# A change to a kernel

A Trainium2 kernel in raw Bass. Each change is traced through the code before it is run; then its result is given, and at the end why.

## The inputs

From the reference program:

~~~python
D_MODEL = 1024
BATCH = 1
SEQ = 512
DEPTH = 1
CHUNK = 64
EPS = 1e-6
POOL_WINDOWS = (2, 4, 8, 16)
POOL_WIDTH = D_MODEL
POOL_GROUP = POOL_WIDTH // len(POOL_WINDOWS)
LRU_WIDTH = D_MODEL
LRU_BLOCKS = 16
LRU_BLOCK = LRU_WIDTH // LRU_BLOCKS
CONV_WIDTH = 4
LRU_C = 8.0
SB_HEADS = 8
SB_HEAD_DIM = 128
SB_WIDTH = SB_HEADS * SB_HEAD_DIM
Q_BLOCK = 128
N_BRANCH = 3
IN_COLS = POOL_WIDTH + LRU_WIDTH + 3 * SB_WIDTH + N_BRANCH * D_MODEL
D_FF = ((8 * D_MODEL + 3 * 256 - 1) // (3 * 256)) * 256
DEPTH_2 = 2
ROPE_THETA = 10000.0
NORM_EPS = 1e-6
F32 = jnp.float32
SSM_HEAD_DIM = 64
SSM_HEADS = D_MODEL // SSM_HEAD_DIM
SSM_INNER = SSM_HEADS * SSM_HEAD_DIM
SSM_STATE = 128
SSM_GROUPS = 2
SSM_CONV_CH = SSM_INNER + 2 * SSM_GROUPS * SSM_STATE
DIFF_HEAD_DIM = 64
DIFF_HEADS = D_MODEL // (2 * DIFF_HEAD_DIM)
DIFF_WIDTH = DIFF_HEADS * 2 * DIFF_HEAD_DIM
EVEN_SIZES = (SSM_INNER, SSM_CONV_CH, SSM_HEADS, DIFF_WIDTH, DIFF_WIDTH, DIFF_WIDTH)
S5_WIDTH = D_MODEL // 2
def setup_inputs(seed=0):
    out = dict(first_inputs(seed))
    for name, value in second_inputs(seed + 1).items():
        if name != "x":
            out[name + "_2"] = value
    return out
def setup_inputs(seed=0):
    import zlib
    import numpy as np
    out = dict(_drawn_inputs(seed))
    spreads = {}
    factors = {'norm_mix': 2.905,
     'b_gate': 8.0,
     'b_rg': 8.0,
     'b_ig': 8.0,
     'q_norm': 8.0,
     'k_norm': 8.0,
     'norm_ffn': 3.538,
     'norm_mix_2': 6.0,
     'ev_conv_b_2': 21.839,
     'ev_d_skip_2': 200.0,
     'ev_gate_norm_2': 32.447,
     'ev_subln_2': 36.679,
     'od_lam_re_2': 64.0,
     'od_lam_im_2': 42.28,
     'od_log_step_2': 49.848,
     'od_b_re_2': 60.496,
     'od_b_im_2': 56.696,
     'od_c_re_2': 59.36,
     'od_c_im_2': 57.288,
     'od_d_skip_2': 49.288,
     'od_b_glu_2': 200.0,
     'od_q_norm_2': 47.436,
     'od_kv_norm_2': 47.797,
     'norm_ffn_2': 7.887,
     'norm_final_2': 191.746}
    for name, (base, spread) in spreads.items():
        noise = np.random.default_rng([zlib.crc32(name.encode()), seed]).standard_normal(out[name].shape)
        drawn = base * np.exp(spread * noise) if base else spread * noise
        out[name] = jnp.asarray(drawn.astype(out[name].dtype))
    for name, factor in factors.items():
        out[name] = (out[name] * factor).astype(out[name].dtype)
    return out
~~~

## The kernel

This version passes the check below. Parts that the changes do not touch are left out, as marked.

~~~python
from contextlib import ExitStack
from itertools import chain
import numpy as np
import concourse.bass as bass
from concourse import mybir
F32 = mybir.dt.float32
F32R = mybir.dt.float32r
I32 = mybir.dt.int32
ALU = mybir.AluOpType
ACT = mybir.ActivationFunctionType
AX = mybir.AxisListType
P = 128
S = 512
D = 1024
KT = D // P
ST = S // P
FF = 2816
FT = FF // P
# ... lines 19 to 22 left out
NS = 5
SLOT = 1024
# ... lines 25 to 51 left out
    tiles_of("qk_a") + tiles_of("v_a") + tiles_of("qk_b") + tiles_of("v_b")
# ... lines 53 to 63 left out
PARTS = {}
USE = {}
PSIZE, PSTART = [], []
# ... lines 67 to 77 left out
    PARTS[_name, _t] = _parts
    USE[_name, _t] = []
# ... lines 80 to 83 left out
PANELS, WEIGHT_FLOATS = len(PSIZE), _at
# ... lines 85 to 120 left out
NC_ = _at
# ... lines 122 to 127 left out
NM = _at
# ... lines 129 to 163 left out
NORMS = [("mix", 8, D), ("ffn1", 8, D), ("mix2", 8, D), ("gate", 8, D), ("ffn2", 8, D), ("mix3", 8, D),
         ("cq", 3, 384), ("ckv", 2, 256), ("ffn3", 8, D), ("final", 8, D)]
NORM, SQ_BASE, ADD_BASE = {}, {}, {}
_at = 0
for _i, (_name, _n, _w) in enumerate(NORMS):
    NORM[_name], SQ_BASE[_name], ADD_BASE[_name] = _i, _at, _at - _i
    _at += _n
BROAD = ("ffn1", "ffn2", "ffn3")
COLS = {n: i for i, n in enumerate(n for n, _, _ in NORMS if n not in BROAD)}
H_BASE = {n: KT * i for i, n in enumerate(("mix", "ffn1", "mix2", "ffn2", "mix3", "ffn3"))}
X_BASE = {n: KT * i for i, n in enumerate(("out1", "down1", "out2b", "down2", "out3b", "down3"))}
class Link:
    def __init__(self, eng, sem):
        self.eng, self.sem, self.count = eng, sem, 0
# ... lines 178 to 181 left out
def run(fill, n):
    for _ in range(n):
        if next(fill, fill) is fill:
            return
def steps_done(items, pattern, steps):
    ends, at = [], 0
# ... lines 188 to 190 left out
    done, at = {}, 0
# ... lines 192 to 198 left out
def build(nc, xt, weights, vectors, late, consts, masks, w_gates, positions, out):
    ctx = ExitStack()
    with ctx:
        def sb(name, shape, dt=F32):
            return ctx.enter_context(nc.sbuf_tensor(name, shape, dt))
        def sem(name):
            return ctx.enter_context(nc.semaphore(name))
        X = sb("X", [P, KT, S])
        at_w = nc.sbuf_base
        w_raw = sb("w_raw", [P, NS, SLOT])
        w_lo = nc.alloc_sbuf_tensor_at("w_lo", [P, NS, SLOT], F32R, offset=at_w)
        w_hi = sb("w_hi", [P, NS, SLOT], F32R)
        V_ = sb("V_", [P, NV])
        C_ = sb("C_", [P, NC_])
        CR = sb("CR", [P, NM], F32R)
        T = sb("T", [P, 4, S])
        ACC = sb("ACC", [P, S])[:]
        SQ = sb("SQ", [P, S])[:]
# ... lines 217 to 219 left out
        RT = cols[:, 0:4]
        RT2 = cols[:, 4:8]
        ROOT = cols[:, 8:12]
        RTG = cols[:, 16:20]
        at_h = nc.sbuf_base
        H32 = sb("H32", [P, 2, KT, S])
        H = nc.alloc_sbuf_tensor_at("H", [P, 2, KT, S], F32R, offset=at_h)
# ... lines 227 to 230 left out
        ps = ctx.enter_context(nc.psum_tensor("ps", [P, 8, S], F32))
        def vec(name, i=0, n=1):
            at = VCOL[name][0] + i
            return V_[:, at:at + n]
        def con(name, rows=slice(0, P)):
            at, n = CCOL[name]
            return C_[rows, at:at + n]
# ... lines 238 to 248 left out
        def area(at, *shape):
            n = int(np.prod(shape))
            assert at + n <= ARENA, (at, n)
            return shaped(A[:, at:at + n], shape)
        def rounded(at, n=S):
# ... lines 254 to 259 left out
        HX = (lambda k: H[:, 0, k, :]), (lambda k: H[:, 1, k, :])
# ... lines 261 to 265 left out
        MASKS32 = area(12288, NM)
# ... lines 267 to 287 left out
        GU = parts_at(0, FT * S)
# ... lines 289 to 342 left out
        def h_tile(i):
            return H32[:, i // 8, i % 8, :]
# ... lines 345 to 352 left out
        SINES = [[T[:, 0, :], T[:, 1, :]], [T[:, 2, :], T[:, 3, :]], [h_tile(0), h_tile(1)], [h_tile(2), h_tile(3)]]
        S5X = [h_tile(6), h_tile(7)]
        S5G = [h_tile(8), h_tile(9)]
        S5H = [[h_tile(10 + 2 * i), h_tile(11 + 2 * i)] for i in range(2)]
        S5T = [h_tile(14), h_tile(15)]
        S5_BANKS = (4, 6)
        def score_banks(s):
            return ((4, 5), (2, 7))[s % 2]
        def probs_mla(pair, a):
            return H32[:, pair % 2, 4 * a:4 * a + 4, :]
        def lvec(name, i=0, n=1):
            at = LCOL[name][0] + i
            return LATE_[:, at:at + n]
        DTN = small[:, 64:128].rearrange("p (t h) -> p t h", t=ST)
        CN = small[:, 128:192].rearrange("p (t h) -> p t h", t=ST)
        s5 = small[:, 64:256].rearrange("p (a b) -> p a b", a=12)
        s_xin = [sem(f"x_loaded{i}") for i in range(4)]
        s_vec, s_con, s_msk, s_late, s_gw, s_pos = (sem("vectors_loaded"), sem("consts_loaded"), sem("masks_loaded"), sem("late_loaded"),
                                             sem("gate_w_loaded"), sem("positions_loaded"))
        w_loaded = [sem(f"w_loaded{i}") for i in range(NS)]
        w_hi_ready = [sem(f"w_hi_ready{i}") for i in range(NS)]
        w_ready = [sem(f"w_ready{i}") for i in range(NS)]
        gemm_done = sem("gemm_done")
        bank_free = [sem(f"bank_free{i}") for i in range(5)]
        v_own, a_own = sem("v_own"), sem("a_own")
        s_sq, s_sqadd, s_acc, s_ncol, s_root, s_rt, s_nspread = (
# ... lines 379 to 385 stand in the diff
            sem("head_sq_ready"), sem("head_sum_ready"), sem("head_mean_ready"), sem("head_rms_ready"),
            sem("head_reciprocal_ready"), sem("head_spread"), sem("qk_ready"))
        s_v, s_vhalf = sem("v_ready"), sem("v_half_summed")
        s_z, s_zf, s_l, s_sp, s_aft, s_aftf, s_arg, s_w, s_o, s_of = (
            sem("z_ready"), sem("z_read"), sem("ln_ready"), sem("keep_ready"), sem("after_ready"),
            sem("after_read"), sem("arg_ready"), sem("w_ready"), sem("o_ready"), sem("o_read"))
# ... lines 392 to 419 left out
            sem("b_spread"), sem("c_spread"), sem("taps_ready"), sem("direct_ready"), sem("states_ready"))
        s_yc = sem("y_s5_ready")
        s_turn, s_gelu, s_regrouped, s_gs = sem("turns_ready"), sem("gelu_ready"), sem("s5_regrouped"), sem("s5_copied")
# ... lines 423 to 428 stand in the diff
        FILL_A = [(tile, 8) for tile in tiles_of("qk_b")] + [item for t in range(2) for item in ((("v_b_half", t), 8), (("v_b", t), 8))]
        PATTERN_A = (6,) * 11 + (7, 7, 6, 5, 5)
        DONE_A = steps_done(FILL_A, PATTERN_A, 16)
# ... lines 432 to 453 left out
        def _(sp):
            def panel(p):
                if p >= NS:
                    sp.wait_ge(gemm_done, p - NS + 1)
                src = weights[PSTART[p]:PSTART[p] + P * PSIZE[p]].rearrange("(p c) -> p c", p=P)
                sp.dma_start(w_raw[:, p % NS, 0:PSIZE[p]], src).then_inc(w_loaded[p % NS], 16)
            def x_part(i):
                sp.dma_start(X[:, 2 * i:2 * i + 2, :],
                             xt[2 * P * i:2 * P * i + 2 * P, :].rearrange("(k p) s -> p k s", p=P)
                             ).then_inc(s_xin[i], 16)
            panel(0)
# ... lines 465 to 477 stand in the diff
            state = {"lo": 0}
            def lo_to(end):
                for p in range(state["lo"], min(end, PANELS)):
                    n = PSIZE[p] // 2
                    pool.wait_ge(w_hi_ready[p % NS], p // NS + 1)
                    for c in (slice(0, n), slice(n, 2 * n)):
                        sub = nc.gpsimd.tensor_tensor(w_lo[:, p % NS, c], w_raw[:, p % NS, c],
                                                      w_hi[:, p % NS, c].bitcast(F32), ALU.subtract)
                    sub.then_inc(w_ready[p % NS], 1)
                state["lo"] = max(state["lo"], end)
            lo_to(last_panel("down2") + 3)
            pool.wait_ge(gemm_done, last_panel("down2") + 1)
# ... lines 490 to 492 left out
            lo_to(PANELS)
        @block.tensor
        def _(pe):
            mm_ = nc.tensor.matmul
            def units(tile, x, arrive=None):
                (bank, use), = USE[tile]
                kt = PARTS[tile][-1][1] + PARTS[tile][-1][2]
                if use:
                    pe.wait_ge(bank_free[bank], use)
                for p, k0, n in PARTS[tile]:
                    pe.wait_ge(w_ready[p % NS], p // NS + 1)
                    for k in range(k0, k0 + n):
                        if arrive:
                            pe.wait_ge(arrive[0], arrive[1] + k + 1)
                        c = slice(P * (k - k0), P * (k - k0) + P)
                        wh, wl, xh, xl = w_hi[:, p % NS, c], w_lo[:, p % NS, c], r(x[0](k)), r(x[1](k))
                        mm_(ps[:, bank, :], r(wh), xh, start=(k == 0), stop=False)
                        mm_(ps[:, bank, :], r(wh), xl, start=False, stop=False)
                        mm = mm_(ps[:, bank, :], r(wl), xh, start=False, stop=(k == kt - 1))
                        if k == k0 + n - 1:
                            mm.then_inc(gemm_done, 1)
                        yield
            def token_units(tile, x):
                kt = PARTS[tile][-1][1] + PARTS[tile][-1][2]
                for q in range(ST):
                    bank, use = USE[tile][q // 2]
                    if q % 2 == 0 and use:
                        pe.wait_ge(bank_free[bank], use)
                    o = ps[:, USE[tile][q // 2][0], 256 * (q % 2):256 * (q % 2) + 256]
                    for p, k0, n in PARTS[tile]:
                        pe.wait_ge(w_ready[p % NS], p // NS + 1)
                        for k in range(k0, k0 + n):
                            c = slice(256 * (k - k0), 256 * (k - k0) + 256)
                            wh, wl = w_hi[:, p % NS, c], w_lo[:, p % NS, c]
                            xh, xl = r(x[0](k)[:, P * q:P * q + P]), r(x[1](k)[:, P * q:P * q + P])
                            mm_(o, xh, r(wh), start=(k == 0), stop=False)
                            mm_(o, xh, r(wl), start=False, stop=False)
                            mm = mm_(o, xl, r(wh), start=False, stop=(k == kt - 1))
                            if tile[0] == "v_b" and q == 1 and k == kt - 1:
                                mm.then_inc(s_vhalf, 1)
                            if q == ST - 1 and k == k0 + n - 1:
                                mm.then_inc(gemm_done, 1)
                            if k % 2:
                                yield
            def tile(name, t, x, arrive=None):
                for _ in units((name, t), x, arrive):
                    pass
# ... lines 540 to 545 stand in the diff
                    mm = mm_(ps[:, bank, b:b + 1], ACC[:, P * b:P * b + P], con("ones")[:, 0:1], start=True, stop=True)
                mm.then_inc(s_ncol, 1)
            def norm_sums(n):
                pe.wait_ge(s_acc, NORM[n] + 1)
                pe.wait_ge(s_rr, NORM[n])
                mm_(ps[:, 7, :], con("ones"), ACC, start=True, stop=True).then_inc(s_nspread, 1)
            def norm_spread(n, bank=7, rt=RT):
                pe.wait_ge(s_rt, COLS[n] + 1)
                if NORM[n]:
                    pe.wait_ge(s_rr, NORM[n])
                for b in range(ST):
                    mm = mm_(ps[:, bank, P * b:P * b + P], rt[:, b:b + 1].to_broadcast([P, P]), con("ident"),
                             start=True, stop=True)
                mm.then_inc(s_nspread, 1)
            def head_sums(g):
# ... lines 561 to 563 left out
                for q in range(4):
                    mm = mm_(ps[32 * q:32 * q + 32, 4, :], con("ones")[:, 0:32], SQH[4 * (g % 2) + q],
                             start=True, stop=True)
                mm.then_inc(s_hnmm, 1)
            def head_spread(i):
                pe.wait_ge(s_hnr, i // 4 + 1)
                if i % 8:
                    pe.wait_ge(s_qk, i)
                else:
                    pe.wait_ge(s_hnq, i // 4 + 2)
# ... lines 574 to 582 stand in the diff
                if t == 5:
                    norm_spread("mix")
                    head_sums(0)
            fill = token_units(("v_a", 0), HX)
            run(fill, 5)
            head_sums(1)
            run(fill, 16)
            pe.wait_ge(s_cr, 1)
            fill = token_units(("v_a", 1), HX)
            for i in range(8):
                run(fill, 2)
                head_spread(i)
            run(fill, 16)
            def logits(c):
                n, j = c // 4, 3 - c % 4
                if c < 2:
                    pe.wait_ge(bank_free[2 + c], uses_through(2 + c, "v_a"))
# ... lines 600 to 603 left out
                mm_(ps[:, 2 + c % 2, 0:P], mask("ident"), mask("neg_keep"), start=False, stop=True).then_inc(s_z, 1)
# ... lines 605 to 654 left out
            def mix_units(t):
                pe.wait_ge(s_p, 2 * (t // 2) + 2)
                return units(("pool_mix", t), (lambda k: POOLED[0](t // 2 * 2 + k), lambda k: POOLED[1](t // 2 * 2 + k)))
            def fill_b():
                for t in range(8):
                    yield from units(("pool_in", t), HX)
                for t in range(8):
                    yield from units(("lru_in", t), HX)
                    yield from mix_units(t)
            attend(1, fill_b(), PATTERN_B)
            def gated(i, x, ready, between=None):
                for j in range(4):
                    tile(f"gate{i}", 2 * j, HX)
                    tile(f"gate{i}", 2 * j + 1, HX)
# ... lines 669 to 688 left out
            together("out1", (0, 1), OM, (s_mg, 0))
            for t in range(2, 8):
                tile("out1", t, OM)
            def ffn(k):
                norm = f"ffn{k}"
                together(f"up{k}", (0, 1), HX, (s_h, H_BASE[norm]))
                norm_sums(norm)
# ... lines 696 to 702 stand in the diff
            norm_cols("mix2")
            tile("dt", 0, HX)
            norm_spread("mix2")
            def turn_dt():
                pe.wait_ge(s_dt0, 1)
                for st in range(ST):
                    mm = nc.tensor.transpose(ps[:, 5, 16 * st:16 * st + 16], DT_RAW[0:16, P * st:P * st + P],
                                             con("ident", slice(0, 16))[:, 0:16])
                mm.then_inc(s_dtt, 1)
            def decay_sums():
                pe.wait_ge(s_dta, 1)
                pe.wait_ge(s_rr, NORM["mix2"] + 1)
# ... lines 715 to 722 left out
            for t in range(2, 12):
                tile("xbc", t, HX)
# ... lines 725 to 728 left out
            def turn_x(t):
# ... lines 730 to 734 left out
                for st in range(ST):
                    mm = nc.tensor.transpose(ps[:, 6 + t % 2, P * st:P * st + P],
                                             XB[:, t, CONV_PAD + P * st:CONV_PAD + P * st + P], con("ident"))
# ... lines 738 to 756 left out
            def rotate(i):
# ... lines 758 to 761 left out
                mm_(ps[:, 2, :], con("rot64"), QD[p][:, n, :], start=True, stop=True).then_inc(s_rot, 1)
# ... lines 763 to 791 left out
            for b in (2, 3):
                pe.wait_ge(bank_free[b], uses_through(b, "z"))
            pe.wait_ge(s_xtf, KT)
# ... lines 795 to 829 left out
            def value_sums(head):
# ... lines 831 to 834 left out
                else:
                    pe.wait_ge(s_rr, NORM["gate"] + 1)
# ... lines 837 to 918 left out
                    mm = nc.tensor.transpose(ps[:, 5 - b % 2, P * q:P * q + P], BW[:, n // 16, n % 16, :], con("ident"))
                mm.then_inc(s_s5t, 1)
            def regroup_in(m):
                pe.wait_ge(s_od, 7 + m)
                if m == 1:
                    pe.wait_ge(s_rr, NORM["ckv"] + 1)
# ... lines 925 to 960 left out
            def outputs_of(s):
# ... lines 962 to 967 left out
                else:
                    pe.wait_ge(bank_free[2], uses_through(2, "od_in"))
# ... lines 970 to 976 left out
            def rotate_mla(i):
# ... lines 978 to 980 left out
                else:
                    pe.wait_ge(s_od, 6)
                    pe.wait_ge(bank_free[3], uses_through(3, "od_in"))
# ... lines 984 to 1058 left out
            def fill_mla():
# ... lines 1060 to 1063 left out
                for t in range(4):
                    yield from units(("glu", t), YG)
                pe.wait_ge(s_yc, 4)
                for t in range(8):
                    yield from units(("out3a", t), YC)
            fill = fill_mla()
            mla_scores(1)
            for s in range(16):
                pair, i = divmod(s, 4)
                n = MLA_FILL[s]
                run(fill, n // 2)
# ... lines 1075 to 1086 left out
                for a in range(2):
                    bank, at = turned_bank(s, a)
                    for kb in range(i + 1):
                        mm = nc.tensor.transpose(ps[:, bank, at + P * kb:at + P * kb + P],
                                                 T[:, 2 * (s % 2) + a, P * kb:P * kb + P], con("ident"))
# ... lines 1092 to 1096 left out
                run(fill, n - n // 2)
                if i == 0 and pair:
                    mla_values(pair - 1)
            run(fill, 1000)
            mla_values(3)
            together("out3b", (0, 1), YD, (s_ym, 0))
# ... lines 1103 to 1110 stand in the diff
            A_ = nc.scalar.activation
            state = {"hi": 0}
            def hi_to(end):
                for p in range(state["hi"], min(end, PANELS)):
                    act.wait_ge(w_loaded[p % NS], 16 * (p // NS + 1))
                    nc.scalar.copy(w_hi[:, p % NS, 0:PSIZE[p]], w_raw[:, p % NS, 0:PSIZE[p]]
                                   ).then_inc(w_hi_ready[p % NS], 1)
                state["hi"] = max(state["hi"], end)
            def finished(name, t):
                hi_to(last_panel(name, t) + 4)
                act.wait_ge(gemm_done, last_panel(name, t) + 1)
            def square(n, k, src):
                if k == 0:
                    A_(ACC, src, ACT.Square).then_inc(s_sq, 1)
                else:
                    if ADD_BASE[n] + k > 1:
                        act.wait_ge(s_sqadd, ADD_BASE[n] + k - 1)
                    A_(SQ, src, ACT.Square).then_inc(s_sq, 1)
            def root_all(n):
                act.wait_ge(s_nspread, NORM[n] + 1)
                A_(R, ps[:, 7, :], ACT.Sqrt, bias=con("eps"), scale=1.0 / D).then_inc(s_root, 1)
# ... lines 1132 to 1152 stand in the diff
            def copy_qk(half, t):
                name = ("qk_a", "qk_b")[half]
                i, (bank, _) = 8 * half + t, USE[name, t][0]
                if i >= 8:
                    act.wait_ge(s_hnmm, i // 4 - 1)
                A_(SQH[i % 8], ps[:, bank, :], ACT.Square).then_inc(s_hn, 1)
                nc.scalar.copy(QK[half][t], ps[:, bank, :]).then_inc(bank_free[bank], 1)
            def head_roots(g):
                act.wait_ge(s_hnq, g + 1)
                link(A_(HM[g % 2], HM[g % 2], ACT.Ln, bias=con("eps"), scale=1.0 / P))
                A_(HM[g % 2], HM[g % 2], ACT.Exp, scale=-0.5).then_inc(s_hnrms, 1)
            def copy_rows(tile, dst, ready, rms=True, rows=range(ST)):
                for q in rows:
                    bank = USE[tile][q // 2][0]
                    link(A_(dst(q), ps[:, bank, 256 * (q % 2):256 * (q % 2) + 256], ACT.Copy,
                            scale=RT[:, q:q + 1] if rms else 1.0))
                    if q % 2:
                        act.sem_inc(bank_free[bank], 1)
                if ready:
                    act.sem_inc(ready, 1)
            for t in range(8):
                finished("qk_a", t)
                copy_qk(0, t)
                if t == 3:
                    root("mix")
            nc.scalar.preload_act_table_set("natural_log_exp_and_others")
            hi_to(last_panel("v_a", 0) + 3)
            head_roots(0)
            head_roots(1)
            act.wait_ge(s_rt, 1)
# ... lines 1183 to 1185 left out
            def log_terms(c):
# ... lines 1187 to 1191 left out
                link(A_(t, t, ACT.Exp, scale=-1.0))
                A_(t, t, ACT.Ln, bias=1.0).then_inc(s_l, 1)
# ... lines 1194 to 1234 left out
            def gate_sigmoid(i, t):
# ... lines 1236 to 1238 left out
                A_(T[:, q, :], T[:, q, :], ACT.Sigmoid, bias=vec("b_gate", 8 * i + t)).then_inc(s_sig, 1)
                hi_to(last_panel(f"gate{i}", t) + 5)
            def lru_acts(j, ahead):
                pair = ((2 * j, 0), (2 * j + 1, 1))
                hi_to(ahead)
                for t, q in pair:
# ... lines 1245 to 1247 left out
                    link(A_(T[:, 2 + q, :], ps[:, 4 + 2 * q, :], ACT.Sigmoid, bias=vec("b_rg", t)))
                    act.sem_inc(s_rgact, 1)
                    act.wait_ge(s_rg, 2 * t + 2)
                    link(A_(U[:, t, PAD:], ps[:, 5 + 2 * q, :], ACT.Sigmoid, bias=vec("b_ig", t)))
                    act.sem_inc(s_rgact, 1)
                hi_to(ahead + 1)
                for t, q in pair:
                    link(A_(LT[q], T[:, 2 + q, :], ACT.Exp, scale=small[:, 32 + t:33 + t]))
                for t, q in pair:
                    link(A_(T[:, 2 + q, :], T[:, 2 + q, :], ACT.Tanh, scale=small[:, 16 + t:17 + t]))
                for t, q in pair:
                    A_(T[:, 2 + q, :], T[:, 2 + q, :], ACT.Sqrt, scale=-1.0).then_inc(s_lsq, 1)
            hi_to(last_panel("gate0", 0) + 4)
            lru_acts(0, last_panel("gate0", 0) + 4)
            for i in range(3):
                for j in range(4):
# ... lines 1264 to 1267 left out
                    hi_to(last_panel(f"gate{i}", 2 * j + 1) + 7)
            x_squares("out1", "ffn1")
            def ffn(k, after, beside=None):
                norm = f"ffn{k}"
                hi_to(last_panel(f"up{k}", 1) + 4)
                root_all(norm)
                hi_to(last_panel(f"up{k}", 1) + 5)
                for j in range(FT):
                    hi_to(last_panel(f"up{k}", 2 * j) + 4)
                    act.wait_ge(s_upg, FT * (k - 1) + j + 1)
                    A_(T[:, j % 2, :], T[:, j % 2, :], ACT.Silu).then_inc(s_silu, 1)
# ... lines 1279 to 1285 stand in the diff
            act.wait_ge(s_par, 1)
            link(A_(small[:, 60:62], small[:, 60:62], ACT.Exp))
            act.sem_inc(s_parx, 1)
            hi_to(last_panel("xbc", 1) + 4)
            root("mix2")
            hi_to(last_panel("dt") + 4)
            def dt_exponential():
                act.wait_ge(s_dtt, 1)
                link(A_(DT_E, ps[:, 5, 0:64], ACT.Abs))
                A_(DT_E, DT_E, ACT.Exp, scale=-1.0).then_inc(s_dt1, 1)
# ... lines 1296 to 1305 left out
            for t in range(12):
# ... lines 1307 to 1314 left out
                hi_to(last_panel("xbc", t) + 4)
                act.wait_ge(s_cv, t + 1)
                A_(XB[:, t, CONV_PAD:], T[:, t % 2, :], ACT.Silu).then_inc(s_xs, 1)
                hi_to(last_panel("xbc", t) + 5)
# ... lines 1319 to 1322 left out
            for t in range(8):
                hi_to(last_panel("z", t) + 4)
# ... lines 1325 to 1327 left out
                if t == 3:
                    act.wait_ge(s_ang, 1)
                    link(A_(SIN, ANG, ACT.Sin))
                    A_(COS, ANG, ACT.Sin, scale=0.5).then_inc(s_sin, 1)
# ... lines 1332 to 1335 left out
            def copy_dqkv(tile):
# ... lines 1337 to 1348 left out
                if name == f"dqk{p}":
                    bank = USE[tile][0][0]
                    link(nc.scalar.copy(QD[p][:, t, :], ps[:, bank, :]))
                    act.sem_inc(bank_free[bank], 1)
# ... lines 1353 to 1356 left out
            for s in range(32):
# ... lines 1358 to 1361 left out
                for a in range(2):
                    act.wait_ge(s_seg, 2 * s + a + 1)
                    A_(T[:, 2 * (s % 2) + a, 0:w], ps[:, 4 + a, 0:w], ACT.Exp,
                       bias=CN[:, i, 2 * pair + a:2 * pair + a + 1]).then_inc(s_e, 1)
# ... lines 1366 to 1375 left out
            def exponentials(c):
# ... lines 1377 to 1380 left out
                for a in range(2):
                    b = 50 + 4 * (c % 2) + a
                    link(A_(EX[:, 2 * (c % 2) + a, 0:w], ps[:, 4 + a, 0:w], ACT.Exp,
                            scale=0.125, bias=small[:, b:b + 1], accum_out=small[:, b + 2:b + 3]))
# ... lines 1385 to 1395 left out
            def head_root(head):
                act.wait_ge(s_os, head + 1)
                link(A_(cols[:, 12:16], ps[:, 7, 0:4], ACT.Ln, bias=con("eps"), scale=1.0 / P))
                A_(cols[:, 12:16], cols[:, 12:16], ACT.Exp, scale=-0.5).then_inc(s_or, 1)
# ... lines 1400 to 1432 left out
            act.dma_start(POSM.bitcast(I32), positions.to_broadcast([P, S])).then_inc(s_pos, 16)
            def sines(s):
# ... lines 1435 to 1439 left out
                A_(cs, cs, ACT.Identity, scale=-2.0, bias=con("ones")[:, 0:1]).then_inc(s_tabx, 1)
# ... lines 1441 to 1461 left out
            def turns(s):
                for t in range(4 * s, 4 * s + 4):
                    turn = A_(TURNS[s][:, CH * (t % 4):CH * (t % 4) + CH], lvec("time", 0, CH), ACT.Copy,
                              scale=s5[:, 2, t:t + 1])
# ... lines 1466 to 1500 left out
            A_(COSM, ANGM, ACT.Sin, scale=0.5).then_inc(s_sin, 1)
# ... lines 1502 to 1508 left out
            def latent(name, t):
# ... lines 1510 to 1513 left out
                act.sem_inc(bank_free[bank], 1)
# ... lines 1515 to 1522 left out
            def halve(m):
                act.wait_ge(s_regrouped, 4 + m + 1)
                A_(in_time(GS[:, m, :]), by_tap(ps[:, 3, :]), ACT.Copy, scale=0.5).then_inc(s_gs, 1)
# ... lines 1526 to 1528 left out
            act.wait_ge(gemm_done, last_panel("od_in") + 1)
# ... lines 1530 to 1545 left out
            def mla_exponentials(s):
# ... lines 1547 to 1550 left out
                for a in range(2):
                    b = 50 + 4 * (s % 2) + a
                    link(A_(T[:, 2 * (s % 2) + a, 0:w], ps[:, score_banks(s)[a], 0:w], ACT.Exp, scale=96.0 ** -0.5,
                            bias=small[:, b:b + 1], accum_out=small[:, b + 2:b + 3]))
                    act.sem_inc(s_ex, 1)
            def beside_mla(s):
                for name, t in DONE_MLA.get(s, []):
                    hi_to(last_panel(name, t) + 5)
# ... lines 1559 to 1562 left out
                    if name == "glu":
                        bank = USE[name, t][0][0]
# ... lines 1565 to 1567 left out
                        link(A_(SG[t % 2], ps[:, bank, :], ACT.Tanh, scale=0.5, bias=HALF_B[:, t:t + 1]))
                        act.sem_inc(bank_free[bank], 1)
# ... lines 1570 to 1586 left out
                    bank, at = turned_bank(s, a)
                    copied = nc.scalar.copy(probs_mla(pair, a)[:, 0:i + 1, P * i:P * i + P],
                                            ps[:, bank, at:at + P * i + P].rearrange("p (k q) -> p k q", q=P))
                copied.then_inc(s_pt, 1)
# ... lines 1591 to 1597 stand in the diff
            v = nc.vector
            def done(name, t):
                dve.wait_ge(gemm_done, last_panel(name, t) + 1)
            def bank_of(name, t):
                return USE[name, t][0][0]
            def split(dst, k, src, s):
                hi, lo = dst[0](k), dst[1](k)
                link(v.tensor_copy(hi, src))
                link(v.tensor_tensor(lo, src, hi.bitcast(F32), ALU.subtract))
                dve.sem_inc(s, 1)
            def scaled(dst, k, src, gain, s):
                hi, lo = dst[0](k), dst[1](k)
                link(v.tensor_scalar(hi, src, gain, None, ALU.mult))
                link(v.scalar_tensor_tensor(lo, src, gain, hi.bitcast(F32), ALU.mult, ALU.subtract))
                dve.sem_inc(s, 1)
            def add_square(n, k):
                dve.wait_ge(s_sq, SQ_BASE[n] + k + 1)
                link(v.tensor_tensor(ACC, ACC, SQ, ALU.add))
                dve.sem_inc(s_sqadd, 1)
                if k == NORMS[NORM[n]][1] - 1:
                    dve.sem_inc(s_acc, 1)
            def rms(n, rt=RT):
                dve.wait_ge(s_root, NORM[n] + 1)
                link(v.reciprocal(rt, ROOT))
                dve.sem_inc(s_rt, 1)
            def copy_rms(n, dst=R, bank=7):
                dve.wait_ge(s_nspread, NORM[n] + 1)
                link(v.tensor_copy(dst, ps[:, bank, :]))
                dve.sem_inc(s_rr, 1)
            def scaled_out(name, t, dst):
                done(name, t)
# ... lines 1629 to 1636 stand in the diff
                    dve.sem_inc(bank_free[bank], 1)
                    dve.sem_inc(s_x, 1)
                    if gain:
                        scaled(HX, t, X[:, t, :], vec(*gain(t)), s_h)
                    if t:
                        add_square(n, t)
            def log1p_steps(out_, e, t, t2):
                link(v.tensor_scalar(t, e, 2.0, None, ALU.add))
                link(v.reciprocal(t, t))
# ... lines 1646 to 1655 left out
            def log1p(out_, e, t, t2):
                for _ in log1p_steps(out_, e, t, t2):
                    pass
# ... lines 1659 to 1665 stand in the diff
            link(v.memset(U[:, :, 0:PAD], 0.0))
            dve.wait_ge(s_small, 1)
            log1p(small[:, 16:24], small[:, 8:16], small[:, 32:40], small[:, 40:48])
            link(v.tensor_scalar(small[:, 0:8], vec("lru_lambda", 0, 8), -1.0, 0.0, ALU.mult, ALU.max))
# ... lines 1670 to 1672 left out
            link(v.tensor_scalar(small[:, 24:25], vec("q_norm"), float(P) ** -0.5, None, ALU.mult))
            rms("mix")
            dve.wait_ge(s_msk, 16)
            link(v.tensor_copy(CR[:], MASKS32))
            dve.sem_inc(s_cr, 1)
            dve.wait_ge(s_con, 16)
            copy_rms("mix")
# ... lines 1680 to 1688 left out
            def scale_head(i):
                half, t = divmod(i, 8)
                dve.wait_ge(s_hnb, i + 1)
                gain = small[:, 24:25] if t < 4 else vec("k_norm")
                link(v.scalar_tensor_tensor(QK[half][t], QK[half][t], gain, ps[:, 4, :], ALU.mult, ALU.mult))
# ... lines 1694 to 1765 left out
            def mixed(t):
# ... lines 1767 to 1769 left out
                dve.sem_inc(bank_free[bank], 1)
# ... lines 1771 to 1807 left out
            def gate_product(i, t):
# ... lines 1809 to 1814 left out
                dve.sem_inc(bank_free[bank], 1)
# ... lines 1816 to 1819 left out
            for t in range(KT):
# ... lines 1821 to 1840 left out
            add_to_x("out1", "ffn1", lambda k: ("norm_ffn", k))
            def ffn(k, after, gain, beside=None):
                norm = f"ffn{k}"
                dve.wait_ge(s_root, NORM[norm] + 1)
                link(v.reciprocal(R, R))
                dve.sem_inc(s_rr, 1)
                for j in range(FT):
                    q = j % 2
                    scaled_out(f"up{k}", 2 * j, T[:, q, :])
                    dve.sem_inc(s_upg, 1)
                    scaled_out(f"up{k}", 2 * j + 1, T[:, 2 + q, :])
                    dve.wait_ge(s_silu, FT * (k - 1) + j + 1)
                    link(v.tensor_tensor(T[:, 2 + q, :], T[:, 2 + q, :], T[:, q, :], ALU.mult))
# ... lines 1854 to 1860 stand in the diff
                link(v.tensor_tensor(l0, l0, V_[:, at + 128 * i + 64:at + 128 * i + 128], ALU.mult))
                link(v.tensor_reduce(small[:, 60 + i:61 + i], l0, AX.X, ALU.add))
            dve.sem_inc(s_par, 1)
            ffn(1, "mix2", lambda k: ("norm_mix_2", k))
            dve.wait_ge(s_parx, 1)
            link(v.tensor_tensor(small[:, 62:63], small[:, 61:62], small[:, 60:61], ALU.subtract))
            link(v.tensor_scalar(small[:, 62:63], small[:, 62:63], -LAM_INIT, None, ALU.add))
            link(v.tensor_scalar(small[:, 63:64], vec("subln"), 1.0 - LAM_INIT, None, ALU.mult))
            rms("mix2")
            copy_rms("mix2")
            def conv_tile(t):
# ... lines 1872 to 1874 left out
                link(v.tensor_scalar(o, XB[:, t, CONV_PAD:], vec("ev_conv_w", 36 + t), vec("ev_conv_b", t),
                                     ALU.mult, ALU.add))
                for k in (2, 1, 0):
                    at = CONV_PAD - 3 + k
                    link(v.scalar_tensor_tensor(o, XB[:, t, at:at + S], vec("ev_conv_w", 12 * k + t), o,
# ... lines 1880 to 1882 left out
            dve.wait_ge(s_con, 16)
            link(v.tensor_copy(RAMP[:, 0:P], con("upto")))
# ... lines 1885 to 1888 left out
            done("dt", 0)
            link(v.tensor_tensor(DT_RAW[0:16], ps[0:16, bank_of("dt", 0), :], R[0:16], ALU.mult))
            dve.sem_inc(bank_free[bank_of("dt", 0)], 1)
            link(v.tensor_scalar(DT_RAW[0:16], DT_RAW[0:16], vec("dt_bias")[0:16], None, ALU.add))
# ... lines 1893 to 1895 left out
            def step_sizes():
                dve.wait_ge(s_dt1, 1)
                for _ in log1p_steps(DT_L, DT_E, DT_T, DT_T2):
# ... lines 1899 to 1983 left out
            def split_y(pair):
                dve.wait_ge(s_sq, SQ_BASE["gate"] + pair + 1)
# ... lines 1986 to 2015 left out
            def add_gated(t):
# ... lines 2017 to 2019 left out
                dve.sem_inc(bank_free[bank], 1)
# ... lines 2021 to 2131 left out
            def fractions(s):
                link(v.tensor_scalar(WHOLES[s], TURNS[s], MAGIC, MAGIC, ALU.add, ALU.subtract))
                v.tensor_tensor(TURNS[s], TURNS[s], WHOLES[s], ALU.subtract).then_inc(s_tab, 1)
# ... lines 2135 to 2261 left out
            def add_s5(t):
                done("out3a", t)
                bank = bank_of("out3a", t)
                link(v.tensor_tensor(X[:, t, :], X[:, t, :], ps[:, bank, :], ALU.add))
                dve.sem_inc(bank_free[bank], 1)
# ... lines 2267 to 2273 left out
            run(last, 1)
            mla_maxima(1)
            for s in range(16):
# ... lines 2277 to 2280 left out
                link(v.reciprocal(small[:, b + 2:b + 4], small[:, b + 2:b + 4]))
# ... lines 2282 to 2292 left out
                if s == 0:
                    run(last, 1)
# ... lines 2295 to 2297 left out
                    split_gelu(0)
                    split_gelu(1)
            beside_mla(16)
# ... lines 2301 to 2311 stand in the diff
        k = a.shape[0]
        return np.stack([a.reshape(k, -1, P), b.reshape(k, -1, P)], axis=2).reshape(k, -1)
    def padded(w, heads, width, at, to=P):
        out = np.zeros((w.shape[0], heads, to), w.dtype)
# ... lines 2316 to 2323 left out
    dq = D + 1536 + 16
    matrix = {
        "pool_in": w_in[:, 0:D], "lru_in": w_in[:, D:2 * D],
        "pool_mix": np.concatenate(list(f["w_pool"][0]), axis=1),
        "out1": f["w_out"][0],
        "xbc": ev[:, D:D + 1536], "z": ev[:, 0:D], "dt": padded(ev[:, D + 1536:dq], 1, 16, 0),
        "out2a": f["ev_w_out_2"][0][:D], "out2b": f["ev_w_out_2"][0][D:],
# ... lines 2331 to 2334 left out
    for i in range(3):
        matrix[f"gate{i}"] = w_in[:, 5 * D + i * D:5 * D + (i + 1) * D]
        matrix[f"branch{i}"] = f["w_branch"][0, i]
    for h, n in enumerate("ab"):
        matrix[f"qk_{n}"] = np.concatenate([w_in[:, c + 512 * h:c + 512 * h + 512] for c in (2 * D, 3 * D)], axis=1)
        matrix[f"v_{n}"] = w_in[:, 4 * D + 512 * h:4 * D + 512 * h + 512]
    for h in range(4):
        matrix[f"dqk{h}"] = np.concatenate([ev[:, dq + i * D + 256 * h:dq + i * D + 256 * h + 256] for i in range(2)],
                                           axis=1)
        matrix[f"dv{h}"] = ev[:, dq + 2 * D + 256 * h:dq + 2 * D + 256 * h + 256]
    for k, (g, u, d) in enumerate([(f["w_ffn_gate"][0], f["w_ffn_up"][0], f["w_ffn_down"][0]),
                                   *[(f["ffn_gate_2"][i], f["ffn_up_2"][i], f["ffn_down_2"][i]) for i in range(2)]]):
        matrix[f"up{k + 1}"] = alternate(g, u)
        matrix[f"down{k + 1}"] = d
# ... lines 2349 to 2351 left out
        for p, k0, n in PARTS[name, t]:
            w = matrix[name][k0 * P:(k0 + n) * P, cols * t:cols * t + cols]
            weights[PSTART[p]:PSTART[p] + P * PSIZE[p]] = w.reshape(n, P, cols).transpose(1, 0, 2).reshape(-1)
    def tiles(a):
# ... lines 2356 to 2358 left out
        for at in (0, 32, 64):
# ... lines 2360 to 2366 left out
        "norm_mix": tiles(f["norm_mix"]), "b_gate": tiles(f["b_gate"]), "pool_scale": tiles(f["pool_scale"]),
# ... lines 2368 to 2376 left out
        "norm_final": tiles(f["norm_final_2"]),
# ... lines 2378 to 2397 left out
    consts, masks = constants()
# ... lines 2399 to 2415 left out
~~~

## The check

Each version is built for the chip and then run in the instruction-level simulator with its race detector on. The run must end, and the outputs must be finite and agree with the reference within bounds. A version can fail by a data race, a semaphore race, a deadlock, NaN or inf, wrong values, a read of memory that it has not written, or a refusal by the build. The simulator fills memory that was never written with NaN and refuses most reads of bytes that still belong to an earlier tile.

## Change 1, to the kernel above

~~~diff
--- before.py
+++ after.py
@@ -379,7 +379,7 @@
             sem("squares_ready"), sem("squares_added"), sem("square_sum_ready"), sem("token_sums_ready"),
             sem("root_ready"), sem("rms_ready"), sem("rms_spread"))
         s_rr = sem("rms_copied")
-        s_h, s_x = sem("h_ready"), sem("x_updated")
+        s_h, s_hhi, s_x = sem("h_ready"), sem("h_high_ready"), sem("x_updated")
         s_cr = sem("masks_ready")
         s_small, s_od = sem("small_ready"), sem("od_ready")
         s_hn, s_hnmm, s_hnq, s_hnrms, s_hnr, s_hnb, s_qk = (
@@ -423,6 +423,7 @@
         s_yg, s_gsig, s_ym, s_mq = sem("glu_in_ready"), sem("glu_gate_ready"), sem("y_odd_ready"), sem("latents_ready")
         s_vm, s_kn = sem("v_mla_ready"), sem("k_mla_ready")
         s_fin, s_out = sem("final_ready"), sem("out_stored")
+        s_fhalf = sem("last_half_ready")
         block = ctx.enter_context(nc.Block())
         def r(ap):
             return ap.bitcast(F32R)
@@ -465,13 +466,17 @@
             x_part(0)
             panel(1)
             x_part(1)
+            panel(2)
             x_part(2)
             x_part(3)
-            for p in range(2, PANELS):
+            for p in range(3, PANELS):
                 panel(p)
-            for k in range(KT):
-                sp.wait_ge(s_fin, k + 1)
-                sp.dma_start(out[P * k:P * k + P, :], area(S * k, S)).then_inc(s_out, 16)
+            for h in range(2):
+                c = slice(256 * h, 256 * h + 256)
+                for k in range(0, KT, 2):
+                    sp.wait_ge(s_fin, KT * h + k + 2)
+                    sp.dma_start(out[P * k:P * k + 2 * P, c].rearrange("(k p) s -> p k s", p=P), H32[:, 0, k:k + 2, c]
+                                 ).then_inc(s_out, 16)
             sp.wait_ge(s_out, 16 * KT)
         @block.gpsimd
         def _(pool):
@@ -540,6 +545,14 @@
             def together(name, ts, x, arrive):
                 for _ in zip(*[units((name, t), x, arrive) for t in ts]):
                     pass
+            def three_ahead(name, x, arrive):
+                a, b, c = [units((name, t), x, arrive) for t in range(3)]
+                for _ in range(4):
+                    next(a)
+                    next(b)
+                run(c, 4)
+                for _ in zip(a, b, c):
+                    pass
             def norm_cols(n, bank=6):
                 pe.wait_ge(s_acc, NORM[n] + 1)
                 for b in range(ST):
@@ -574,9 +587,9 @@
                 row = mask("head")[:, i % 4:i % 4 + 1].to_broadcast([P, P])
                 mm_(ps[:, 4, :], row, HR[0](i // 4), start=True, stop=False)
                 mm_(ps[:, 4, :], row, HR[1](i // 4), start=False, stop=True).then_inc(s_hnb, 1)
-            together("qk_a", (0, 1), HX, (s_h, H_BASE["mix"]))
+            three_ahead("qk_a", HX, (s_h, H_BASE["mix"]))
             pe.wait_ge(s_con, 16)
-            for t in range(2, 8):
+            for t in range(3, 8):
                 tile("qk_a", t, HX)
                 if t == 3:
                     norm_cols("mix")
@@ -696,7 +709,7 @@
                 for t in range(2, 2 * FT):
                     tile(f"up{k}", t, HX)
                 tile(f"down{k}", 0, GU, (s_gu, FT * (k - 1)))
-                for t in range(1, 8):
+                for t in range(1, 7 if k == 3 else 8):
                     tile(f"down{k}", t, GU)
             ffn(1)
             together("xbc", (0, 1), HX, (s_h, H_BASE["mix2"]))
@@ -1103,8 +1116,41 @@
             for t in range(2, 8):
                 tile("out3b", t, YD)
             ffn(3)
-            norm_cols("final")
-            norm_spread("final")
+            def final_cols(h):
+                pe.wait_ge(s_acc, NORM["final"] + h + 1)
+                for b in (2 * h, 2 * h + 1):
+                    mm = mm_(ps[:, 6, b:b + 1], ACC[:, P * b:P * b + P], con("ones")[:, 0:1], start=True, stop=True)
+                mm.then_inc(s_ncol, 1)
+            def final_spread(h):
+                pe.wait_ge(s_rt, COLS["final"] + h + 1)
+                if h == 0:
+                    pe.wait_ge(s_rr, NORM["final"])
+                for b in (2 * h, 2 * h + 1):
+                    mm = mm_(ps[:, 7, P * b:P * b + P], RT[:, b:b + 1].to_broadcast([P, P]), con("ident"),
+                             start=True, stop=True)
+                mm.then_inc(s_nspread, 1)
+            (bank, use), = USE["down3", 7]
+            pe.wait_ge(bank_free[bank], use)
+            for h in range(2):
+                c = slice(256 * h, 256 * h + 256)
+                for p, k0, n in PARTS["down3", 7]:
+                    pe.wait_ge(w_ready[p % NS], p // NS + 1)
+                    for k in range(k0, k0 + n):
+                        if h == 1 and k == 9:
+                            final_cols(0)
+                        if h == 1 and k == 15:
+                            final_spread(0)
+                        at = slice(P * (k - k0), P * (k - k0) + P)
+                        wh, wl, xh, xl = w_hi[:, p % NS, at], w_lo[:, p % NS, at], r(GU[0](k)[:, c]), r(GU[1](k)[:, c])
+                        mm_(ps[:, bank, c], r(wh), xh, start=(k == 0), stop=False)
+                        mm_(ps[:, bank, c], r(wh), xl, start=False, stop=False)
+                        mm = mm_(ps[:, bank, c], r(wl), xh, start=False, stop=(k == FT - 1))
+                        if h == 1 and k == k0 + n - 1:
+                            mm.then_inc(gemm_done, 1)
+                        if h == 0 and k == FT - 1:
+                            mm.then_inc(s_fhalf, 1)
+            final_cols(1)
+            final_spread(1)
         @block.scalar
         def _(act):
             link = Link(act, a_own)
@@ -1132,21 +1178,24 @@
             def root(n, bank=6):
                 act.wait_ge(s_ncol, COLS[n] + 1)
                 A_(ROOT, ps[:, bank, 0:4], ACT.Sqrt, bias=con("eps"), scale=1.0 / NORMS[NORM[n]][2]).then_inc(s_root, 1)
-            def x_squares(name, n):
-                for t in range(8):
+            def x_squares(name, n, tiles=8):
+                for t in range(tiles):
                     hi_to(last_panel(name, t) + 4)
                     act.wait_ge(s_x, X_BASE[name] + t + 1)
                     square(n, t, X[:, t, :])
             act.dma_start(V_[:], vectors).then_inc(s_vec, 16)
-            hi_to(2)
-            act.dma_start(C_[:], consts).then_inc(s_con, 16)
-            act.dma_start(MASKS32, masks).then_inc(s_msk, 16)
+            hi_to(1)
+            act.wait_ge(s_vec, 16)
+            for i in range(4):
+                act.wait_ge(s_xin[i], 16)
+                for k in (2 * i, 2 * i + 1):
+                    A_(HX[0](k), X[:, k, :], ACT.Copy, scale=vec("norm_mix", k)).then_inc(s_hhi, 1)
+                hi_to(i + 2)
+                if i == 0:
+                    act.dma_start(C_[:], consts).then_inc(s_con, 16)
+                    act.dma_start(MASKS32, masks).then_inc(s_msk, 16)
             for k in range(KT):
-                act.wait_ge(s_xin[k // 2], 16)
                 square("mix", k, X[:, k, :])
-                if k == 1:
-                    hi_to(NS)
-            act.wait_ge(s_vec, 16)
             link(A_(small[:, 0:8], vec("lru_lambda", 0, 8), ACT.Abs))
             A_(small[:, 8:16], small[:, 0:8], ACT.Exp, scale=-1.0).then_inc(s_small, 1)
             act.wait_ge(s_con, 16)
@@ -1279,7 +1328,7 @@
                     hi_to(last_panel(f"up{k}", 2 * j) + 7)
                     if beside:
                         beside(j)
-                x_squares(f"down{k}", after)
+                x_squares(f"down{k}", after, 7 if k == 3 else 8)
             act.dma_start(POS.bitcast(I32), positions.to_broadcast([P, S])).then_inc(s_pos, 16)
             ffn(1, "mix2")
             link(A_(small[:, 192:208], vec("a_log", 0, 16), ACT.Exp))
@@ -1591,7 +1640,15 @@
             beside_mla(15)
             x_squares("out3b", "ffn3")
             ffn(3, "final")
-            root("final")
+            for h in range(2):
+                c = slice(256 * h, 256 * h + 256)
+                act.wait_ge(s_x, X_BASE["down3"] + 7 + h + 1)
+                if h == 0:
+                    act.wait_ge(s_sqadd, ADD_BASE["final"] + 6)
+                A_(SQ[:, c], X[:, 7, c], ACT.Square).then_inc(s_sq, 1)
+                act.wait_ge(s_ncol, COLS["final"] + h + 1)
+                A_(ROOT[:, 2 * h:2 * h + 2], ps[:, 6, 2 * h:2 * h + 2], ACT.Sqrt, bias=con("eps"), scale=1.0 / D
+                   ).then_inc(s_root, 1)
         @block.vector
         def _(dve):
             link = Link(dve, v_own)
@@ -1629,8 +1686,8 @@
                 bank = bank_of(name, t)
                 link(v.tensor_tensor(dst, ps[:, bank, :], R, ALU.mult))
                 dve.sem_inc(bank_free[bank], 1)
-            def add_to_x(name, n, gain):
-                for t in range(8):
+            def add_to_x(name, n, gain, tiles=8):
+                for t in range(tiles):
                     done(name, t)
                     bank = bank_of(name, t)
                     link(v.tensor_tensor(X[:, t, :], X[:, t, :], ps[:, bank, :], ALU.add))
@@ -1659,7 +1716,10 @@
             dve.wait_ge(s_vec, 16)
             for k in range(KT):
                 dve.wait_ge(s_xin[k // 2], 16)
-                scaled(HX, k, X[:, k, :], vec("norm_mix", k), s_h)
+                dve.wait_ge(s_hhi, k + 1)
+                link(v.scalar_tensor_tensor(HX[1](k), X[:, k, :], vec("norm_mix", k), HX[0](k).bitcast(F32),
+                                            ALU.mult, ALU.subtract))
+                dve.sem_inc(s_h, 1)
             for k in range(1, KT):
                 add_square("mix", k)
             link(v.memset(UP[:, :, 0:PAD], 0.0))
@@ -1854,7 +1914,7 @@
                     split(GU, j, T[:, 2 + q, :], s_gu)
                     if beside and (j == 2 or j > 5):
                         run(beside, 1 if j < FT - 1 else 1000)
-                add_to_x(f"down{k}", after, gain)
+                add_to_x(f"down{k}", after, gain, 7 if k == 3 else 8)
             at = VCOL["lambdas"][0]
             for i in range(2):
                 l0 = V_[:, at + 128 * i:at + 128 * i + 64]
@@ -2301,11 +2361,37 @@
             mla_tile(3)
             add_to_x("out3b", "ffn3", lambda k: ("norm_ffn_2", 8 + k))
             ffn(3, "final", None)
-            rms("final")
-            dve.wait_ge(s_nspread, NORM["final"] + 1)
-            for k in range(KT):
-                v.scalar_tensor_tensor(area(S * k, S), X[:, k, :], vec("norm_final", k), ps[:, 7, :],
-                                       ALU.mult, ALU.mult).then_inc(s_fin, 1)
+            def halves(h):
+                return slice(256 * h, 256 * h + 256)
+            def last_x(h):
+                bank, c = bank_of("down3", 7), halves(h)
+                link(v.tensor_tensor(X[:, 7, c], X[:, 7, c], ps[:, bank, c], ALU.add))
+                dve.sem_inc(s_x, 1)
+            def last_square(h):
+                dve.wait_ge(s_sq, SQ_BASE["final"] + 7 + h + 1)
+                link(v.tensor_tensor(ACC[:, halves(h)], ACC[:, halves(h)], SQ[:, halves(h)], ALU.add))
+                dve.sem_inc(s_acc, 1)
+            def final_rms(h):
+                dve.wait_ge(s_root, NORM["final"] + h + 1)
+                link(v.reciprocal(RT[:, 2 * h:2 * h + 2], ROOT[:, 2 * h:2 * h + 2]))
+                dve.sem_inc(s_rt, 1)
+            def products(h, tiles):
+                dve.wait_ge(s_nspread, NORM["final"] + h + 1)
+                for k in tiles:
+                    v.scalar_tensor_tensor(H32[:, 0, k, halves(h)], X[:, k, halves(h)], vec("norm_final", k),
+                                           ps[:, 7, halves(h)], ALU.mult, ALU.mult).then_inc(s_fin, 1)
+            dve.wait_ge(s_fhalf, 1)
+            last_x(0)
+            last_square(0)
+            final_rms(0)
+            products(0, range(0, 5))
+            done("down3", 7)
+            last_x(1)
+            products(0, range(5, 7))
+            last_square(1)
+            products(0, range(7, 8))
+            final_rms(1)
+            products(1, range(KT))
 def pack(inputs):
     f = {n: np.asarray(a) for n, a in inputs.items()}
     def alternate(a, b):
~~~

### Trace

1. Hunks in order.
- H1, H2: new semaphores `s_hhi`, `s_fhalf`.
- H3 (SP): `panel(2)` moves ahead of `x_part(2)`; output goes out as 8 DMAs from `H32[:, 0, k:k + 2, c]`, waiting on `s_fin`.
- H4, H5 (PE): `three_ahead` runs qk_a tiles 0 to 2; the loop starts at 3.
- H6 (PE): `down3` runs tiles 0 to 6 in `ffn`.
- H7 (PE): tile 7 of `down3` in two 256-column halves of one `bank`; `final_cols` on bank 6, `final_spread` on bank 7.
- H8 (ACT): `x_squares` gains `tiles`; ACT writes `HX[0](k)`, increments `s_hhi`; `hi_to` and the consts DMAs move.
- H9, H10 (ACT): 7 squares, then per-half square and root.
- H11, H13 (DVE): `add_to_x` with 7 tiles.
- H12 (DVE): only the low part of HX.
- H14 (DVE): per-half tail, products into `H32`.

2. H3, H8, H12, start. SP waits for nothing before panel 5. ACT: `hi_to(1)`, then for i = 0..3 waits `s_xin[i] >= 16`, writes two `HX[0]` tiles, calls `hi_to(2)`, `hi_to(3)`, `hi_to(4)`, `hi_to(5)`. Panels 0 to 4 are below NS = 5 and load without `gemm_done`, so none of these waits depends on PE. The removed `act.wait_ge(s_xin[k // 2], 16)` and `s_vec` wait both stand earlier now, ahead of `square("mix", ...)`. DVE reads `HX[0](k)` after `s_hhi >= k + 1`, an increment attached to the ACT write. PE waits `s_h >= k + 1`, raised after DVE's linked low part, so the ACT write is covered through DVE. The ACT operand is an SBUF F32R output with a pointer `scale`; `w_hi` already takes an F32R output from `nc.scalar.copy`, and `copy_rows` uses Copy with a pointer scale. hi + lo still equals x times gain. Closed by `dve.wait_ge(s_hhi, k + 1)`.

3. H4, `three_ahead`. Each generator yields 8 times (kt = 8). a and b take k = 0..3, c takes k = 0..3, then `zip` takes k = 4..7 in order a, b, c. With one 1024-float panel per tile (8 × 128 = SLOT), `gemm_done` reaches 1, 2, 3 in panel order. Do three open groups share a bank? `USE` is left out; the bank assignment cannot be read. c needs `w_ready[2]`, which follows `hi_to(3)` at i = 1, independent of PE. The skipped t = 2 trip had no `if` branch in the printed lines.

4. H6 to H14, semaphore counts. NORM["final"] = 9. COLS: mix 0, mix2 1, gate 2, mix3 3, cq 4, ckv 5, final 6. SQ_BASE["final"] = 8·6 + 3 + 2 + 8 = 61, ADD_BASE = 52. X_BASE["down3"] = 40.
- `s_x`: 7 tiles give 47; `last_x(0)` 48, `last_x(1)` 49; ACT waits 48, 49.
- `s_sqadd`: `add_square` for k = 1..6 gives 58; ACT waits 52 + 6 = 58 before reusing SQ.
- `s_sq`: 7 squares give 68; halves 69, 70; DVE waits 61 + 7 + h + 1 = 69, 70.
- `s_acc`: k never reaches 7 in `add_square`, so `last_square` gives 10, 11; PE waits 10, 11.
- `s_ncol`, `s_rt`: 7, 8. `s_root`, `s_nspread`: 10, 11.
- `s_fin`: half 0 gives 5 + 2 + 1 = 8 in tile order, half 1 up to 16. SP waits 2, 4, 6, 8, then 10..16; 8 DMAs give 128 = 16·KT.
All counts agree.

5. Deadlock? PE stops at h = 1, k = 9 for `s_acc >= 10`: needs `s_fhalf` (issued at h = 0, k = 21), `last_x(0)`, ACT square, `last_square(0)`. All earlier. At k = 15 `s_rt >= 7` needs `final_cols(0)`, root, `final_rms(0)`. DVE `products(0, 0..4)` needs `final_spread(0)`, then `done("down3", 7)`. Tile 7 holds 22 × 128 = 2816 floats, three panels, within 5 slots although `gemm_done` comes only at h = 1. At h = 0, k = 21 is also the last k of its panel, but only `s_fhalf` is attached. No cycle.

6. H7 against H14, the bank of tile 7. PE raises `s_fhalf` on the last matmul of half 0 and goes straight to h = 1, k = 0: `mm_(ps[:, bank, c], ..., start=(k == 0))` with c = 256:512. Its only waits up to k = 8 are `w_ready`, already met in the h = 0 pass. DVE, released by `s_fhalf >= 1`, runs `last_x(0)`, reading `ps[:, bank, 0:256]`. Does anything keep these apart? The first PE wait that follows `last_x(0)` is `s_acc >= 10` at k = 9. So 27 matmuls (k = 0..8) write columns 256:512 of the bank, all 128 partitions, unordered against the DVE read of columns 0:256. The Trainium skill, "PSUM — Partial Sum Buffer", states that a TensorE write and a VectorE read on the same bank and quadrant collide even at disjoint columns, and that guarding must be by bank and quadrant, not address. The overlap is by design on every schedule. The `start` of half 1 clears bits, not data, so half 0's values survive; the fault is the conflict, not the sum.

7. Is the same pattern in the passing code? `token_units` also splits a bank in halves, but `s_vhalf` fires at q == 1, after both halves of the first bank are written, and q = 2, 3 use `USE[tile][1]`. The passing code avoids the overlap that step 6 finds.

8. Banks 6 and 7. `final_cols(1)` waits `s_acc >= 11`; `last_square(1)` follows `final_rms(0)` on DVE, which waited for root(0)'s read of bank 6. Ordered. `final_spread(1)` writes bank 7 columns 256:512 after `s_rt >= 8`; `final_rms(1)` is linked and comes after `products(0, 7)` on DVE's FIFO. Those products carry `then_inc(s_fin)` and no link, so the order rests on completion of the later reciprocal; a lesser suspicion, and later than step 6. `products(0, 7)` reads `X[:, 7, 0:256]`, written by the linked `last_x(0)`.

9. `H32[:, 0]` reuse. Its last readers are the `up3` matmuls through `H`; DVE has waited `gemm_done` for `down3` tiles, which follow them on PE in program order. Every stored region is written by `products` before its `s_fin` count. SQ halves are disjoint; `SQ[:, 256:512]` was last read by the add counted in `s_sqadd = 58`. Both close.

10. Weighing. Counts, deadlock and values close. The unordered PE write and DVE read of the `down3` tile 7 bank in step 6 is certain on every schedule and is met before the bank 7 question. The residual doubt is whether the detector tracks PSUM by bank or by bytes. The forecast is a data race from a PSUM bank conflict at `last_x(0)`.

Verdict before the run: it fails with a data race (chance of passing: 17 in 100).

### Result

The version failed with a data race.

~~~text
PsumBankConflict: PSUM bank conflict (core 0): DVE READ(ps) and the earlier PE WRITE(ps) both use PSUM bank 3, partitions 0-31, and nothing orders them: the earlier instruction is PE instruction #10895 and engine DVE is only synchronized with PE instructions through #10876.
Prior Instruction I-14796 :  PE Matmult out=[dt.float32@ps_set+1792:[[4096, 128], [1, 256]]] in=[dt.float32r@split3072_4849_set+256:[[512, 128], [1, 256]], dt.float32r@w_hi_set+3840:[[5120, 128], [1, 128]]] start_tensor_calc=False stop_tensor_calc=False tile_size=(128, 128) tile_position=(0, 0) 
Current Instruction I-23363 : DVE TensorTensor wait:S[last_half_ready]>=1 out=[dt.float32@X_set+3584:[[4096, 128], [1, 256]]] in=[dt.float32@X_set+3584:[[4096, 128], [1, 256]], dt.float32@ps_set+1536:[[4096, 128], [1, 256]]] op=AluOpType.add  update:S[v_own]++1
~~~

## Trying a fix

Step 6 found it: DVE I-23363 is `last_x(0)` at `ps_set+1536`, bank 3; PE I-14796 is half 1 at `+1792`, #10895, past #10876 that `last_half_ready` covers. A repair must give half 1 its own bank; 5 lies outside the five `bank_free` banks and keeps the overlap.

~~~diff
--- before.py
+++ after.py
@@ -1134,4 +1134,5 @@
             for h in range(2):
                 c = slice(256 * h, 256 * h + 256)
+                o = ps[:, (bank, 5)[h], c]
                 for p, k0, n in PARTS["down3", 7]:
                     pe.wait_ge(w_ready[p % NS], p // NS + 1)
@@ -1143,7 +1144,7 @@
                         at = slice(P * (k - k0), P * (k - k0) + P)
                         wh, wl, xh, xl = w_hi[:, p % NS, at], w_lo[:, p % NS, at], r(GU[0](k)[:, c]), r(GU[1](k)[:, c])
-                        mm_(ps[:, bank, c], r(wh), xh, start=(k == 0), stop=False)
-                        mm_(ps[:, bank, c], r(wh), xl, start=False, stop=False)
-                        mm = mm_(ps[:, bank, c], r(wl), xh, start=False, stop=(k == FT - 1))
+                        mm_(o, r(wh), xh, start=(k == 0), stop=False)
+                        mm_(o, r(wh), xl, start=False, stop=False)
+                        mm = mm_(o, r(wl), xh, start=False, stop=(k == FT - 1))
                         if h == 1 and k == k0 + n - 1:
                             mm.then_inc(gemm_done, 1)
@@ -2365,5 +2366,5 @@
                 return slice(256 * h, 256 * h + 256)
             def last_x(h):
-                bank, c = bank_of("down3", 7), halves(h)
+                bank, c = (bank_of("down3", 7), 5)[h], halves(h)
                 link(v.tensor_tensor(X[:, 7, c], X[:, 7, c], ps[:, bank, c], ALU.add))
                 dve.sem_inc(s_x, 1)
~~~

Half 0 stays in bank 3 and PE never writes that bank again, so `last_x(0)` is safe. Half 1 uses bank 5, whose earlier readers likely end before ffn(3), and PE has since waited for later DVE and ACT work. No count changes. Banks 6 and 7 are reused only behind `s_acc` and `s_rt`. The main risk is a late fault that the conflict hid, in the tail's semaphores or the output DMAs; the counts argue against one. Chance of passing: 87 in 100.

The patched version passed the check.

The run confirms that a bank of its own for half 1 removes the conflict, and that the rest of the tail passes (the patched version was not run on a chip). The patch cures the fault and gives up neither an overlap nor a part of the change. That bank 5 is free by then was partly a guess: some of its earlier readers stand in left-out lines, and the run found no conflict there. No other place had to be changed for the check to pass. The try's sentence that a repair must give half 1 its own bank is too strong: a PE wait for `last_x(0)` before the first matmul of half 1 would also order the two, but it would give up the overlap.

## Why change 1 failed

The Trainium skill, "PSUM — Partial Sum Buffer", gives the rule: two engines on one bank and quadrant collide even at disjoint columns. It reports status 1004 and mostly wrong data for colliding readers, so `last_x(0)` could read wrong values on the chip (not run). Before the change `add_to_x` read tile 7 only after `done(name, t)`, when all its matmuls had finished.

The trace in hindsight. Step 6 decided it and holds. The result settles step 10's doubt: for accesses of two engines the detector tracks PSUM by bank and quadrant. Step 8's suspicion about bank 7 was not borne out in the check: the patched version still writes both halves of the spread to bank 7, with the same waits, and passes. Step 3 left the bank assignment open because `USE` is left out. Step 5's "three panels" rested on the left-out `PARTS`, and step 7's claim that q = 2 uses another bank on the left-out `USE`.

To carry over. When a PSUM output is split by columns so that a reader can start on the first half early, check whether the matmuls of the second half write the same bank and quadrant while that read is unordered with them. Disjoint columns do not separate the accesses of two engines, such as a TensorE write and a VectorE read; a different bank, a different quadrant or a wait does.
